# A change to a kernel

A Trainium2 kernel in raw Bass. Each change is traced through the code before it is run; then its result is given, and at the end why.

## The inputs

From the reference program:

~~~python
D_MODEL = 2048
BATCH = 1
SEQ = 256
DEPTH = 2
EPS = 1e-6
MLA_HEADS = 8
MLA_Q_RANK = 512
MLA_KV_RANK = 256
MLA_NOPE = 128
MLA_ROPE = 64
MLA_V = 128
MLA_OUT = MLA_HEADS * MLA_V
ROPE_BASE = 10000.0
Q_BLOCK = 128
SSD_HEADS = 8
SSD_HEAD_DIM = 64
SSD_GROUPS = 2
SSD_STATE = 128
SSD_CONV = 4
SSD_CHUNK = 128
SSD_INNER = SSD_HEADS * SSD_HEAD_DIM
SSD_CONV_DIM = SSD_INNER + 2 * SSD_GROUPS * SSD_STATE
GLA_HEADS = 4
GLA_HEAD_K = 64
GLA_HEAD_V = 128
GLA_GATE_RANK = 16
GLA_GATE_TAU = 16.0
GLA_CHUNK = 64
GLA_KD = GLA_HEADS * GLA_HEAD_K
GLA_VD = GLA_HEADS * GLA_HEAD_V
D_FF = 5632
FFN_CONV = 3
D_MIX = MLA_OUT + SSD_INNER + GLA_VD
IN_SIZES = (MLA_Q_RANK, MLA_KV_RANK, MLA_ROPE,
            SSD_INNER, SSD_CONV_DIM, SSD_HEADS,
            GLA_KD, GLA_KD, GLA_VD, GLA_GATE_RANK, GLA_VD)
D_IN = MLA_Q_RANK + MLA_KV_RANK + MLA_ROPE + SSD_INNER + SSD_CONV_DIM + SSD_HEADS + 2 * GLA_KD + 2 * GLA_VD + GLA_GATE_RANK
~~~

The reference program's inputs, by name, type and shape:

~~~text
x: float32 [1, 256, 2048]
attn_norm: float32 [2, 2048]
w_in: float32 [2, 2048, 3928]
mla_q_norm: float32 [2, 512]
mla_w_uq: float32 [2, 512, 1536]
mla_kv_norm: float32 [2, 256]
mla_w_ukv: float32 [2, 256, 2048]
ssd_conv_w: float32 [2, 4, 1024]
ssd_conv_b: float32 [2, 1024]
ssd_dt_bias: float32 [2, 8]
ssd_a_log: float32 [2, 8]
ssd_d: float32 [2, 8]
ssd_norm: float32 [2, 512]
gla_w_gk: float32 [2, 16, 256]
gla_b_gk: float32 [2, 256]
gla_norm: float32 [2, 128]
w_out: float32 [2, 2048, 2048]
ffn_norm: float32 [2, 2048]
ffn_w_gate: float32 [2, 2048, 5632]
ffn_w_up: float32 [2, 2048, 5632]
ffn_dw_w: float32 [2, 3, 5632]
ffn_dw_b: float32 [2, 5632]
ffn_w_down: float32 [2, 5632, 2048]
final_norm: float32 [2048]
~~~

## The kernel

This version passes the check below. Parts that the changes do not touch are left out, as marked.

~~~python
import numpy as np
import concourse.bass as bass
from concourse import mybir
from contextlib import ExitStack
F32 = mybir.dt.float32
F32R = mybir.dt.float32r
U8 = mybir.dt.uint8
ALU = mybir.AluOpType
ACT = mybir.ActivationFunctionType
AX = mybir.AxisListType
P = 128
D = 2048
T = 256
DEPTH = 2
EPS = 1e-6
KT = D // P
TP = T // P
HEADS_MLA, ROPE = 8, 64
SCALE = float((128 + 64) ** -0.5)
SSD_H, SSD_P, SSD_TAPS, XBC = 8, 64, 4, 8
GLA_CH = 64
GLA_TAU = 16.0
LEVELS = 6
FT = 44
HALF = FT // 2
FTAPS = 3
T_XBC, T_Z, T_CQ, T_CKV, T_GQ, T_GK, T_GV, T_GR, T_MIX = 0, 8, 12, 16, 18, 20, 22, 26, 30
IN_ORDER = [T_MIX, *range(T_XBC, T_XBC + 8), *range(T_GV, T_GV + 4), *range(T_GQ, T_GQ + 2), *range(T_GK, T_GK + 2),
            *range(T_CQ, T_CQ + 4), *range(T_CKV, T_CKV + 2), *range(T_Z, T_Z + 4), *range(T_GR, T_GR + 4)]
IN_TILES = 31
# ... lines 31 to 36 left out
OFFSET = CHUNK // PIECES
# ... lines 38 to 70 left out
C_UNUSED, C_FFN, C_QG, C_KVG, C_SSDG, C_DSK, C_GLAG, C_BGK = 0, 16, 32, 36, 38, 42, 46, 47
C_DTB, C_ALOG, C_CONV, C_CONVB, C_FW, C_FB, C_WGK = 49, 57, 65, 97, 105, 237, 281
NPAR = C_WGK + 256
K_ID, K_ONES, K_SWAP, K_TRI, K_COS, K_SIN, K_MASK = 0, 128, 256, 384, 512, 768, 1024
NCONST = K_MASK + 384
def build(nc, x_in, gains_in, params_in, consts_in, masks_in, front_in, out_in, gate_in, down_in, y_out):
    ctx = ExitStack()
    with ctx:
        def sb(name, shape, dt=F32, where=ctx):
            return where.enter_context(nc.sbuf_tensor(name, shape, dt))
# ... lines 81 to 84 left out
        par = sb("par", [P, NPAR])
        const = sb("const", [P, NCONST])
# ... lines 87 to 89 left out
        sqt = sb("sqt", [P, T])
# ... lines 91 to 98 stand in the diff
        with ExitStack() as second:
            dec = sb("dec", [P, TP, SSD_H, P], F32, second)
# ... lines 101 to 113 left out
        with ExitStack() as first:
# ... lines 115 to 122 stand in the diff
                dsx = sb("dsx", [P, SSD_H * SSD_P], F32, mixers)
            with ExitStack() as start:
                x_sq = sb("x_sq", [P, KT, T], F32, start)
# ... lines 126 to 135 left out
        ones = const[:, K_ONES:K_ONES + P]
        swap = const[:, K_SWAP:K_SWAP + P]
        tri = const[:, K_TRI:K_TRI + P]
# ... lines 139 to 142 left out
        bank = [ctx.enter_context(nc.psum_tensor(f"bank{i}", [P, 512], F32)) for i in range(8)]
        def scol(i, n=1):
            return small[:, i:i + n]
# ... lines 146 to 148 left out
        y_ssd = proj[:, T_XBC:T_XBC + 4, :]
# ... lines 150 to 156 left out
        qs = flat(proj[:, T_GQ:T_GQ + 2, :])
        ks = flat(proj[:, T_GK:T_GK + 2, :])
        kp = proj[:, T_CQ, :]
        ropet = proj[:, T_CQ + 1:T_CQ + 5, :]
# ... lines 161 to 171 stand in the diff
        s_consts_loaded = sem("consts_loaded")
        s_masks_set = sem("masks_set")
        s_params_loaded = sem("params_loaded")
        s_params_free = sem("params_free")
# ... lines 176 to 188 left out
        s_conv_step = sem("conv_step")
        s_conv_ready = sem("conv_ready")
        s_silu_ready = sem("silu_ready")
# ... lines 192 to 200 left out
        s_mla_rstd = sem("mla_rstd")
# ... lines 202 to 204 left out
        s_rope_swapped = sem("rope_swapped")
        s_k_rope = sem("k_rope")
        s_k_dup = sem("k_dup")
# ... lines 208 to 227 left out
        s_acum_ready = sem("acum_ready")
        s_acum_copied = sem("acum_copied")
# ... lines 230 to 241 left out
        s_y_gated = sem("y_gated")
        s_y_sq = sem("y_sq")
        s_y_sums = sem("y_sums")
        s_y_log = sem("y_log")
        s_y_rstd = sem("y_rstd")
        s_y_normed = sem("y_normed")
        s_y_hi = sem("y_hi")
        s_ssd_cat = sem("ssd_cat")
# ... lines 250 to 255 left out
        s_gl_diff = sem("gl_diff")
        s_gl_e = sem("gl_e")
# ... lines 258 to 260 left out
        s_gl_k = sem("gl_k")
# ... lines 262 to 267 left out
        s_gl_s = sem("gl_s")
# ... lines 269 to 271 left out
        s_gl_olog = sem("gl_olog")
        s_gl_orstd = sem("gl_orstd")
        s_gl_y = sem("gl_y")
        s_gl_hi = sem("gl_hi")
        s_gl_cat = sem("gl_cat")
        s_gl_scan = sem("gl_scan")
        s_final_ready = sem("final_ready")
        s_passed_act = sem("passed_act")
# ... lines 280 to 291 stand in the diff
        s_ssq_zeroed = sem("ssq_zeroed")
        raw_landed = [sem(f"raw_landed{i}") for i in range(RAW * PIECES)]
        bank_free = [sem(f"bank_free{i}") for i in range(4)]
        def mla_evac(engine, on_act, L, c0, c, piece):
# ... lines 296 to 298 left out
            copy = nc.scalar.copy if on_act else nc.vector.tensor_copy
# ... lines 300 to 314 left out
        def _(sp):
            sp.dma_start(gains[:], gains_in).then_inc(s_gains_loaded, 16)
            for k in range(4):
                at = slice(4 * k, 4 * k + 4)
                sp.dma_start(x[:, at, :], x_in[:, at, :]).then_inc(s_x_loaded[k], 16)
            def load(source, row, chunk, j, widths=WIDE, pieces=range(PIECES)):
                for piece in pieces:
                    sp.wait_ge(s_lo_ready, chunk * PIECES + (piece + 1))
                    first, n = widths[0] * piece, widths[piece]
                    sp.dma_start(raw[:, j % RAW, OFFSET * piece:OFFSET * piece + n],
                                 source[bass.ds(row, 1), :, first:first + n].rearrange("a p n -> p (a n)")
# ... lines 326 to 331 stand in the diff
                with sp.Fori(0, 4) as i:
# ... lines 333 to 341 left out
            for k in range(4):
                sp.wait_ge(s_final_ready, 4 * k + 4)
                sp.dma_start(y_out[:, 4 * k:4 * k + 4, :], x[:, 4 * k:4 * k + 4, :]).then_inc(s_y_stored, 16)
            sp.wait_ge(s_y_stored, 64)
        @block.gpsimd
        def _(pool):
# ... lines 348 to 366 stand in the diff
                act.wait_ge(raw_landed[PIECES * (j % RAW) + piece], quad * 32 + 16 * (j // RAW + 1))
                act.wait_ge(s_pieces_used, chunk * PIECES + (piece + 1))
                slot = slice(OFFSET * piece, OFFSET * piece + widths[piece])
                nc.scalar.copy(w_hi[:, j % SPLIT, slot], raw[:, j % RAW, slot]).then_inc(s_hi_ready, 1)
            def refresh(tile, nth, gain):
                act.wait_ge(s_x_ready, nth + 1)
                act.sem_inc(s_passed_act, 1)
                nc.scalar.activation(h_hi[:, bass.ds(tile, 1), :], x[:, bass.ds(tile, 1), :], ACT.Copy,
                                     scale=gain).then_inc(s_h_hi_ready, 1)
# ... lines 376 to 391 left out
            with act.Fori(0, DEPTH) as L:
# ... lines 393 to 412 left out
                for s in range(N_OUT):
# ... lines 414 to 420 left out
                        mla_evac(act, True, L, c0, s - N_MLA, 1)
# ... lines 422 to 427 stand in the diff
                        nc.scalar.activation(scol(48, 16), scol(32, 16), ACT.Ln, bias=1.0).then_inc(s_dt_log, 1)
                    if s == 7:
                        act.wait_ge(s_seg_ready, 4 * L + 2)
                        nc.scalar.activation(scol(128, 8), scol(120, 8), ACT.Exp).then_inc(s_ds_exp, 1)
                        nc.scalar.activation(dec[:, 0], dec[:, 0], ACT.Exp).then_inc(s_seg_exp, 1)
# ... lines 433 to 446 left out
                    if s == 11:
                        act.wait_ge(s_xs_t, 3 * (L + 1))
                        nc.scalar.copy(btok, bank[7][:, 0:256]).then_inc(s_btok_ready, 1)
                    if s == 14:
                        act.wait_ge(s_state_ready, L + 1)
                        nc.scalar.copy(sst, bank[5][:, :]).then_inc(s_state_copied, 1)
                        act.wait_ge(s_gl_v, L + 1)
# ... lines 454 to 465 stand in the diff
                    if s == 23:
# ... lines 467 to 474 stand in the diff
                        nc.scalar.activation(lat_rstd[:, 1, :], bank[3][:, T:2 * T], ACT.Ln, bias=eps[:], scale=1.0 / 256).then_inc(s_mla_log, 1)
                        act.wait_ge(s_mla_log, 2 * (L + 1))
                        nc.scalar.activation(lat_rstd, lat_rstd, ACT.Exp, scale=-0.5).then_inc(s_mla_rstd, 1)
                    if s == 27:
                        for k in range(6):
# ... lines 480 to 518 stand in the diff
                    if k - 2 in HEAD_AT:
# ... lines 520 to 574 left out
        def _(dve):
# ... lines 576 to 590 left out
            dve.sem_inc(s_lo_ready, RAW * PIECES)
            dve.sem_inc(s_params_free, 1)
            for b in range(4):
                dve.sem_inc(bank_free[b], 1)
            dve.wait_ge(s_gains_loaded, 16)
            for k in range(KT):
                dve.wait_ge(s_start_hi, k + 1)
# ... lines 598 to 603 stand in the diff
                def step(self, ins):
                    ins.then_inc(self.counted, 1)
                    self.n += 1
                def settle(self):
                    dve.wait_ge(self.counted, self.before + self.n)
            with dve.Fori(0, DEPTH) as L:
# ... lines 610 to 619 left out
                def take(s):
                    after_piece(s, 1)
                    nc.vector.tensor_tensor(proj[:, IN_ORDER[s], :], bank[s % 2][:, 0:T], rstd[:],
# ... lines 623 to 640 stand in the diff
                    for g in range(2):
# ... lines 642 to 651 left out
                        dve.sem_inc(s_seg_ready, 1)
                def level_distances(batch):
# ... lines 654 to 660 stand in the diff
                    settle()
                    dve.sem_inc(s_gl_diff, 1)
# ... lines 663 to 673 stand in the diff
                    for q in range(2):
                        dve.wait_ge(s_gl_lvl, 14 * L + 2 * e + q + 1)
                        if e:
                            dve.wait_ge(s_gl_put, 14 * L + 2 * e - 1 + q)
                        else:
                            dve.wait_ge(s_gl_zero, L + 1)
                        dve.sem_inc(s_passed_dve, 1)
                        nc.vector.copy_predicated(attn[:, q, :].rearrange("p (n t) -> p n t", n=4),
                                                  which.unsqueeze(1).to_broadcast([P, 4, P]),
                                                  bank[4 + 2 * (e % 2) + q][:, :].rearrange("p (n t) -> p n t", n=4)).then_inc(s_gl_put, 1)
# ... lines 684 to 723 left out
                for s in range(N_OUT):
# ... lines 725 to 730 left out
                        mla_evac(dve, False, L, c0, s - N_MLA, 0)
# ... lines 732 to 739 stand in the diff
                                                     par[:, C_DTB:C_DTB + 8].unsqueeze(1).to_broadcast([P, TP, 8]), ALU.add))
# ... lines 741 to 747 stand in the diff
                        settle()
# ... lines 749 to 752 left out
                        dve.wait_ge(s_a_ready, L + 1)
# ... lines 754 to 764 stand in the diff
                        segments(1)
                    if s == 9:
                        dve.wait_ge(s_gl_pre, L + 1)
                        for k in range(2):
                            step(nc.vector.tensor_scalar(g_raw[:, k * T:(k + 1) * T], bank[2][:, k * T:(k + 1) * T],
                                                         par[:, C_BGK + k:C_BGK + k + 1], None, ALU.add))
# ... lines 771 to 777 stand in the diff
                                                            op0=ALU.min, op1=ALU.subtract))
# ... lines 779 to 785 stand in the diff
                                                    scol(80 + 8 * c, 8).unsqueeze(2).to_broadcast([P, 8, SSD_P]),
# ... lines 787 to 802 left out
                    if s == 13:
                        dve.wait_ge(s_ea_exp, 2 * (L + 1))
                        for g in range(2):
                            nc.vector.tensor_tensor(cea[:, 4 * g:4 * g + 4, :], cea[:, 4 * g:4 * g + 4, :],
                                                    xc[:, 6 + g:7 + g, P:T].to_broadcast([P, 4, P]), ALU.mult).then_inc(s_cea_ready, 1)
                        level_distances(0)
                    if s == 14:
                        g_v = g_cum.rearrange("p (n b) -> p n b", b=GLA_CH)
                        step(nc.vector.tensor_tensor(kq[:, 0, :].rearrange("p (n b) -> p n b", b=GLA_CH),
                                                     g_v[:, :, GLA_CH - 1:GLA_CH].to_broadcast([P, 8, GLA_CH]), g_v, ALU.subtract))
                        step(nc.vector.tensor_copy(kq[:, 1, :], g_cum))
# ... lines 814 to 819 stand in the diff
                            step(nc.vector.scalar_tensor_tensor(out=y_ssd[:, k, :], in0=xc[:, k, :],
# ... lines 821 to 824 left out
                        dve.sem_inc(s_y_skip, 1)
                    if s == 17:
# ... lines 827 to 829 left out
                        nc.vector.tensor_tensor(kq[:, 0, :], kq[:, 0, :], ks, ALU.mult).then_inc(s_gl_kd, 1)
                        settle()
                        dve.wait_ge(s_gl_qs, L + 1)
                        nc.vector.tensor_tensor(kq[:, 1, :], kq[:, 1, :], qs, ALU.mult).then_inc(s_gl_qe, 1)
                        level_queries(0)
                    if s == 18:
# ... lines 836 to 855 stand in the diff
                        for first, n, which in ((T_CQ, 4, 0), (T_CKV, 2, 1)):
                            nc.vector.tensor_tensor(proj[:, first:first + n, :], proj[:, first:first + n, :],
# ... lines 858 to 866 stand in the diff
                        for k in range(6):
                            dve.wait_ge(s_mla_hi, 6 * L + k + 1)
                            nc.vector.scalar_tensor_tensor(out=cata_lo[:, k, :], in0=proj[:, T_CQ + k, :],
# ... lines 870 to 877 stand in the diff
                        step(nc.vector.tensor_tensor(ropet[0:64, 0, :], bank[3][0:64, 0:T], sin[0:64, :], ALU.mult))
                        step(nc.vector.tensor_tensor(kp[0:64, :], proj[0:64, T_MIX, :], cos[0:64, :], ALU.mult))
# ... lines 880 to 910 stand in the diff
                            step(nc.vector.tensor_tensor(ropet[:, 2 * b:2 * b + 2, :], bank[6 + b][:, :].rearrange("p (a t) -> p a t", a=2),
                                                         sin.unsqueeze(1).to_broadcast([P, 2, T]), ALU.mult))
# ... lines 913 to 923 stand in the diff
                    if k in HEAD_AT:
# ... lines 925 to 1037 left out
        def _(pe):
# ... lines 1039 to 1063 left out
            with pe.Fori(0, DEPTH) as L:
                c0 = L * CHUNKS
                mix = proj[:, T_MIX, :]
                def mla_chunk(c):
                    j = (N_MLA + c) % 4
                    for piece in range(PIECES):
                        piece_ready(c0 + N_MLA + c, piece)
                        for n, b in enumerate(mla_banks(c, piece)):
# ... lines 1072 to 1082 left out
                            else:
                                at = slice(n * P, n * P + P)
# ... lines 1085 to 1090 left out
                def gla_level(e):
                    for q in range(2):
# ... lines 1093 to 1099 stand in the diff
                                                    start=True, stop=True)
                        last.then_inc(s_gl_lvl, 1)
# ... lines 1102 to 1131 left out
                for s in range(N_OUT):
                    if s == 1:
                        pe.wait_ge(s_consts_loaded, 16)
                        norm_sums(L * 2 * KT)
                    if s == 2:
                        pe.wait_ge(s_in_taken, IN_TILES * L + 1)
                        pe.wait_ge(s_rstd_ready, 2 * L + 1)
                        pe.sem_inc(s_passed_pe, 1)
                        for c in range(TP):
# ... lines 1141 to 1152 stand in the diff
                    if s == 8:
# ... lines 1154 to 1157 left out
                    if s == 11:
                        pe.wait_ge(s_silu_ready, 3 * L + 1)
# ... lines 1160 to 1206 left out
                    if s == 20:
                        pe.wait_ge(s_gl_k, 2 * L + 1)
# ... lines 1209 to 1219 stand in the diff
                        gla_update(2)
                        for k in range(4):
                            nc.tensor.matmul(bank[3][:, 0:T], ones, lat_sq[:, k, :], start=k == 0, stop=k == 3)
                        for k in range(2):
# ... lines 1224 to 1242 stand in the diff
                            rows = slice(64 * q, 64 * q + 64)
                            for hp in range(2):
                                head = 2 * hp + q
                                for c in range(TP):
# ... lines 1247 to 1249 left out
                                    for n in (2 * c, 2 * c + 1):
                                        if n == 0:
                                            continue
                                        at = slice(hp * T + n * 64, hp * T + (n + 1) * 64)
# ... lines 1254 to 1270 stand in the diff
                            last.then_inc(s_rope_swapped, 1)
# ... lines 1272 to 1342 left out
    at = lambda start, n: order.extend(range(start, start + n))
# ... lines 1344 to 1347 left out
        mix = np.zeros((D, P), f)
# ... lines 1349 to 1420 left out
~~~

## The check

Each version is built for the chip and then run in the instruction-level simulator with its race detector on. The run must end, and the outputs must be finite and agree with the reference within bounds. A version can fail by a data race, a semaphore race, a deadlock, NaN or inf, wrong values, a read of memory that it has not written, or a refusal by the build. The simulator fills memory that was never written with NaN and refuses most reads of bytes that still belong to an earlier tile.

## Change 1, to the kernel above

~~~diff
--- before.py
+++ after.py
@@ -91,8 +91,13 @@
         rstd = sb("rstd", [P, T])
         eps = sb("eps", [P, 1])
         small = sb("small", [P, 256])
-        catb_hi = sb("catb_hi", [P, 8, T], F32R)
-        catb_lo = sb("catb_lo", [P, 8, T], F32R)
+        with ExitStack() as first:
+            catb_hi = sb("catb_hi", [P, 8, T], F32R, first)
+            catb_lo = sb("catb_lo", [P, 8, T], F32R, first)
+        with ExitStack() as second:
+            e_fine = sb("e_fine", [P, 3, 2 * T], F32, second)
+            q_fine = sb("q_fine", [P, 3, 2 * T], F32, second)
+        sb("catb_region", [P, 16 * T])
         with ExitStack() as first:
             cata_hi = sb("cata_hi", [P, 8, T], F32R, first)
             cata_lo = sb("cata_lo", [P, 8, T], F32R, first)
@@ -115,8 +120,8 @@
             proj = sb("proj", [P, IN_TILES, T], F32, first)
             with ExitStack() as mixers:
                 xc = sb("xc", [P, XBC, T], F32, mixers)
-                e3 = sb("e3", [P, 3, 2 * T], F32, mixers)
-                q3 = sb("q3", [P, 3, 2 * T], F32, mixers)
+                e_coarse = sb("e_coarse", [P, 3, 2 * T], F32, mixers)
+                q_coarse = sb("q_coarse", [P, 3, 2 * T], F32, mixers)
                 kq = sb("kq", [P, 2, 2 * T], F32, mixers)
                 attn = sb("attn", [P, 2, 4 * P], F32, mixers)
                 gm = sb("gm", [P, 4, P], F32, mixers)
@@ -161,11 +166,12 @@
         lat_sq = xc[:, 0:6, :]
         lat_rstd = xc[:, 6:8, :]
         kd_t = gm[:].rearrange("p (b h) n -> p b h n", b=TP)
-        g_raw, g_neg = e3[:, 0, :], e3[:, 1, :]
+        g_raw, g_neg = e_coarse[:, 0, :], e_coarse[:, 1, :]
         sum_rstd = dsx[:, 0:T]
-        o_sq = e3[:].rearrange("p a t -> p (a t)")[:, 0:1024].rearrange("p (a t) -> p a t", a=2)
-        o_rstd = q3[:].rearrange("p a t -> p (a t)")[:, 0:1024].rearrange("p (a t) -> p a t", a=2)
+        o_sq = e_coarse[:].rearrange("p a t -> p (a t)")[:, 0:1024].rearrange("p (a t) -> p a t", a=2)
+        o_rstd = q_coarse[:].rearrange("p a t -> p (a t)")[:, 0:1024].rearrange("p (a t) -> p a t", a=2)
         o_y = attn
+        e_levels, q_levels = (e_coarse, e_fine), (q_coarse, q_fine)
         def sem(name):
             return ctx.enter_context(nc.semaphore(name))
         s_x_loaded = [sem(f"x_loaded{i}") for i in range(4)]
@@ -280,12 +286,15 @@
         s_passed_dve = sem("passed_dve")
         s_passed_pe = sem("passed_pe")
         s_gains_loaded = sem("gains_loaded")
+        s_start_sq = sem("start_sq")
         s_start_sum = sem("start_sum")
+        s_passed_pool = sem("passed_pool")
         s_masks_loaded = sem("masks_loaded")
         s_start_hi = sem("start_hi")
         s_in_taken = sem("in_taken")
         s_y_skip = sem("y_skip")
         s_gl_kq = sem("gl_kq")
+        s_gl_oy = sem("gl_oy")
         s_gl_kqd = sem("gl_kqd")
         s_gl_kd = sem("gl_kd")
         s_gl_qe = sem("gl_qe")
@@ -326,6 +335,8 @@
                                  ).then_inc(raw_landed[PIECES * (j % RAW) + piece], 16)
             with sp.Fori(0, DEPTH) as L:
                 c0 = L * CHUNKS
+                sp.wait_ge(s_params_free, L + 1)
+                sp.dma_start(par[:], params_in[bass.ds(L, 1), :, :].rearrange("a p n -> p (a n)")).then_inc(s_params_loaded, 16)
                 with sp.Fori(0, 9) as i:
                     for j in range(4):
                         load(front_in, L * 36 + i * 4 + j, c0 + i * 4 + j, j)
@@ -348,19 +359,36 @@
             for k in range(4):
                 at = slice(4 * k, 4 * k + 4)
                 pool.wait_ge(s_x_loaded[k], 16)
-                nc.gpsimd.tensor_tensor(x_sq[:, at, :], x[:, at, :], x[:, at, :], ALU.mult).then_inc(s_start_sum, 1)
-            pool.dma_start(const[:], consts_in).then_inc(s_consts_loaded, 16)
+                nc.gpsimd.tensor_tensor(x_sq[:, at, :], x[:, at, :], x[:, at, :], ALU.mult).then_inc(s_start_sq, 1)
+                if k == 1:
+                    pool.dma_start(const[:], consts_in).then_inc(s_consts_loaded, 16)
             pool.dma_start(masks_raw[:], masks_in).then_inc(s_masks_loaded, 16)
-            for k, n in enumerate((8, 4, 2)):
-                pool.wait_ge(s_start_sum, 4 + k)
-                nc.gpsimd.tensor_tensor(x_sq[:, 0:n, :], x_sq[:, 0:n, :], x_sq[:, n:2 * n, :], ALU.add).then_inc(s_start_sum, 1)
-            pool.wait_ge(s_start_sum, 7)
+            pool.wait_ge(s_start_sq, 4)
+            nc.gpsimd.tensor_tensor(x_sq[:, 8:12, :], x_sq[:, 8:12, :], x_sq[:, 12:16, :], ALU.add).then_inc(s_start_sum, 1)
+            pool.wait_ge(s_start_sum, 2)
+            nc.gpsimd.tensor_tensor(x_sq[:, 0:4, :], x_sq[:, 0:4, :], x_sq[:, 8:12, :], ALU.add).then_inc(s_start_sum, 1)
+            pool.wait_ge(s_start_sum, 3)
+            nc.gpsimd.tensor_tensor(x_sq[:, 0:2, :], x_sq[:, 0:2, :], x_sq[:, 2:4, :], ALU.add).then_inc(s_start_sum, 1)
+            pool.wait_ge(s_start_sum, 4)
             nc.gpsimd.tensor_tensor(ssq[:], x_sq[:, 0, :], x_sq[:, 1, :], ALU.add).then_inc(s_ssq_added, 1)
             pool.wait_ge(s_masks_loaded, 16)
             nc.gpsimd.tensor_copy(masks[:], masks_raw[:]).then_inc(s_masks_set, 1)
             with pool.Fori(0, DEPTH) as L:
-                pool.wait_ge(s_params_free, L + 1)
-                pool.dma_start(par[:], params_in[bass.ds(L, 1), :, :].rearrange("a p n -> p (a n)")).then_inc(s_params_loaded, 16)
+                for t in range(XBC):
+                    pool.wait_ge(s_in_taken, IN_TILES * L + (t + 2))
+                    for k in range(SSD_TAPS):
+                        at = C_CONV + SSD_TAPS * t + SSD_TAPS - 1 - k
+                        tap = par[:, at:at + 1]
+                        if k:
+                            pool.wait_ge(s_conv_step, (L * XBC + t) * 3 + k)
+                        pool.sem_inc(s_passed_pool, 1)
+                        if k == 0:
+                            nc.gpsimd.tensor_scalar(xc[:, t, :], proj[:, t, :], tap, par[:, C_CONVB + t:C_CONVB + t + 1],
+                                                    ALU.mult, ALU.add).then_inc(s_conv_step, 1)
+                        else:
+                            nc.gpsimd.scalar_tensor_tensor(
+                                out=xc[:, t, k:T], in0=proj[:, t, 0:T - k], scalar=tap, in1=xc[:, t, k:T],
+                                op0=ALU.mult, op1=ALU.add).then_inc(s_conv_step if k < 3 else s_conv_ready, 1)
         @block.scalar
         def _(act):
             def hi(chunk, quad, j, piece, widths=WIDE):
@@ -422,6 +450,7 @@
                     if s == 2:
                         act.wait_ge(s_params_loaded, 16 * (L + 1))
                         nc.scalar.activation(scol(64, 8), par[:, C_ALOG:C_ALOG + 8], ACT.Exp).then_inc(s_neg_a, 1)
+                    if s == 3:
                         act.wait_ge(s_dt_abs, L + 1)
                         nc.scalar.activation(scol(32, 16), scol(16, 16), ACT.Exp).then_inc(s_dt_exp, 1)
                         act.wait_ge(s_dt_exp, L + 1)
@@ -454,12 +483,15 @@
                         for c in range(TP):
                             nc.scalar.copy(v_gla[:, c, :], bank[2 + c][:, :]).then_inc(s_gl_vcopied, 1)
                         act.wait_ge(s_gl_diff, 2 * L + 1)
-                        nc.scalar.activation(e3[:], e3[:], ACT.Exp, scale=1.0 / GLA_TAU).then_inc(s_gl_e, 1)
+                        nc.scalar.activation(e_coarse[:], e_coarse[:], ACT.Exp, scale=1.0 / GLA_TAU).then_inc(s_gl_e, 1)
                     if s == 15:
                         act.wait_ge(s_gl_kqd, L + 1)
                         nc.scalar.activation(kq[:], kq[:], ACT.Exp, scale=1.0 / GLA_TAU).then_inc(s_gl_kq, 1)
                         act.wait_ge(s_in_taken, IN_TILES * L + 15)
                         nc.scalar.activation(qs, qs, ACT.Copy, scale=GLA_CH ** -0.5).then_inc(s_gl_qs, 1)
+                    if s == 16:
+                        act.wait_ge(s_gl_diff, 2 * L + 2)
+                        nc.scalar.activation(e_fine[:], e_fine[:], ACT.Exp, scale=1.0 / GLA_TAU).then_inc(s_gl_e, 1)
                     if s == 19:
                         act.wait_ge(s_gl_kt, L + 1)
                         nc.scalar.copy(kd_t, bank[2][:, :].rearrange("p (b h n) -> p b h n", b=TP, h=2)).then_inc(s_gl_ktc, 1)
@@ -467,8 +499,6 @@
                         act.wait_ge(s_in_taken, IN_TILES * L + 23)
                         act.wait_ge(s_y_skip, L + 1)
                         nc.scalar.activation(lat_sq, proj[:, T_CQ:T_CQ + 6, :], ACT.Square).then_inc(s_mla_sq, 1)
-                        act.wait_ge(s_gl_diff, 2 * L + 2)
-                        nc.scalar.activation(e3[:], e3[:], ACT.Exp, scale=1.0 / GLA_TAU).then_inc(s_gl_e, 1)
                     if s == 25:
                         act.wait_ge(s_mla_sums, L + 1)
                         nc.scalar.activation(lat_rstd[:, 0, :], bank[3][:, 0:T], ACT.Ln, bias=eps[:], scale=1.0 / 512).then_inc(s_mla_log, 1)
@@ -480,39 +510,39 @@
                             act.wait_ge(s_mla_normed, 2 * L + (1 if k < 4 else 2))
                             nc.scalar.activation(cata_hi[:, k, :], proj[:, T_CQ + k, :], ACT.Copy,
                                                  scale=par[:, C_QG + k:C_QG + k + 1]).then_inc(s_mla_hi, 1)
-                        act.wait_ge(s_in_taken, IN_TILES * L + 27)
-                        nc.scalar.activation(z, z, ACT.Silu).then_inc(s_silu_ready, 1)
-                    if s == 28:
-                        act.wait_ge(s_y_gated, L + 1)
-                        nc.scalar.activation(z, y_ssd, ACT.Square).then_inc(s_y_sq, 1)
-                    if s == 30:
                         act.wait_ge(s_gl_o, L + 1)
                         for q in range(2):
                             nc.scalar.activation(o_sq[:, q, :], bank[4 + q][:, :], ACT.Square).then_inc(s_gl_osq, 1)
-                        act.wait_ge(s_in_taken, IN_TILES * (L + 1))
-                        nc.scalar.activation(proj[:, T_GR:T_GR + 4, :], proj[:, T_GR:T_GR + 4, :], ACT.Silu).then_inc(s_silu_ready, 1)
-                        act.wait_ge(s_y_sums, L + 1)
-                        nc.scalar.activation(sum_rstd, bank[2][:, 0:T], ACT.Ln, bias=eps[:], scale=1.0 / 512).then_inc(s_y_log, 1)
-                        act.wait_ge(s_y_log, L + 1)
-                        nc.scalar.activation(sum_rstd, sum_rstd, ACT.Exp, scale=-0.5).then_inc(s_y_rstd, 1)
-                    if s == 31:
-                        act.wait_ge(s_k_rope, L + 1)
-                        nc.scalar.copy(kp[64:128, :], kp[0:64, :]).then_inc(s_k_dup, 1)
-                        act.wait_ge(s_y_normed, L + 1)
-                        for k in range(4):
-                            nc.scalar.activation(catb_hi[:, k, :], y_ssd[:, k, :], ACT.Copy,
-                                                 scale=par[:, C_SSDG + k:C_SSDG + k + 1]).then_inc(s_y_hi, 1)
-                    if s == 32:
+                        act.wait_ge(s_in_taken, IN_TILES * L + 27)
+                        nc.scalar.activation(z, z, ACT.Silu).then_inc(s_silu_ready, 1)
+                    if s == 29:
                         act.wait_ge(s_gl_osum, L + 1)
                         for q in range(2):
                             nc.scalar.activation(o_rstd[:, q, :], bank[6 + q][:, :], ACT.Ln, bias=eps[:],
                                                  scale=1.0 / P).then_inc(s_gl_olog, 1)
                         act.wait_ge(s_gl_olog, 2 * (L + 1))
                         nc.scalar.activation(o_rstd, o_rstd, ACT.Exp, scale=-0.5).then_inc(s_gl_orstd, 1)
-                    if s == 34:
+                        act.wait_ge(s_y_gated, L + 1)
+                        nc.scalar.activation(z, y_ssd, ACT.Square).then_inc(s_y_sq, 1)
+                    if s == 30:
+                        act.wait_ge(s_in_taken, IN_TILES * (L + 1))
+                        nc.scalar.activation(proj[:, T_GR:T_GR + 4, :], proj[:, T_GR:T_GR + 4, :], ACT.Silu).then_inc(s_silu_ready, 1)
+                    if s == 31:
+                        act.wait_ge(s_k_rope, L + 1)
+                        nc.scalar.copy(kp[64:128, :], kp[0:64, :]).then_inc(s_k_dup, 1)
+                        act.wait_ge(s_y_sums, L + 1)
+                        nc.scalar.activation(sum_rstd, bank[6][:, 0:T], ACT.Ln, bias=eps[:], scale=1.0 / 512).then_inc(s_y_log, 1)
+                        act.wait_ge(s_y_log, L + 1)
+                        nc.scalar.activation(sum_rstd, sum_rstd, ACT.Exp, scale=-0.5).then_inc(s_y_rstd, 1)
+                    if s == 32:
                         act.wait_ge(s_gl_y, L + 1)
                         nc.scalar.copy(catb_hi[:, 4:8, :].rearrange("p (h q) t -> p q h t", q=2),
                                        o_y.rearrange("p q (h t) -> p q h t", h=2)).then_inc(s_gl_hi, 1)
+                    if s == 33:
+                        act.wait_ge(s_y_normed, L + 1)
+                        for k in range(4):
+                            nc.scalar.activation(catb_hi[:, k, :], y_ssd[:, k, :], ACT.Copy,
+                                                 scale=par[:, C_SSDG + k:C_SSDG + k + 1]).then_inc(s_y_hi, 1)
                 for k in range(2 * KT):
                     if k in HEAD_AT:
                         head_weights(HEAD_AT[k])
@@ -598,6 +628,8 @@
                 nc.vector.scalar_tensor_tensor(out=h_lo[:, k, :], in0=x[:, k, :], scalar=gains[:, k:k + 1],
                                                in1=h_hi[:, k, :].bitcast(F32), op0=ALU.mult,
                                                op1=ALU.subtract).then_inc(s_h_ready, 1)
+            dve.wait_ge(s_start_sq, 2)
+            nc.vector.tensor_tensor(x_sq[:, 0:4, :], x_sq[:, 0:4, :], x_sq[:, 4:8, :], ALU.add).then_inc(s_start_sum, 1)
             class Steps:
                 def __init__(self, counted, before):
                     self.counted, self.before, self.n = counted, before, 0
@@ -623,18 +655,6 @@
                                             ALU.mult).then_inc(bank_free[s % 2], 1)
                     dve.wait_ge(bank_free[s % 2], L * TURNS[s % 2] + (TURN["in", s] + 2))
                     dve.sem_inc(s_in_taken, 1)
-                def convolve(t):
-                    for k in range(SSD_TAPS):
-                        at = C_CONV + SSD_TAPS * t + SSD_TAPS - 1 - k
-                        tap = par[:, at:at + 1]
-                        if k == 0:
-                            nc.vector.tensor_scalar(xc[:, t, :], proj[:, t, :], tap, par[:, C_CONVB + t:C_CONVB + t + 1],
-                                                    ALU.mult, ALU.add).then_inc(s_conv_step, 1)
-                        else:
-                            dve.wait_ge(s_conv_step, (L * 8 + t) * 3 + k)
-                            nc.vector.scalar_tensor_tensor(
-                                out=xc[:, t, k:T], in0=proj[:, t, 0:T - k], scalar=tap, in1=xc[:, t, k:T],
-                                op0=ALU.mult, op1=ALU.add).then_inc(s_conv_step if k < 3 else s_conv_ready, 1)
                 two8 = lambda ap: ap.rearrange("p (c h) -> p c h", c=TP)
                 heads = lambda ap: ap.rearrange("p (h q) -> p h q", h=8)
                 def segments(c):
@@ -654,7 +674,7 @@
                     for e in range(3):
                         size = GLA_CH >> (3 * batch + e + 1)
                         g_v = g_cum.rearrange("p (n b) -> p n b", b=2 * size)
-                        e_v = e3[:, e, :].rearrange("p (n b) -> p n b", b=2 * size)
+                        e_v = e_levels[batch][:, e, :].rearrange("p (n b) -> p n b", b=2 * size)
                         ref = g_v[:, :, size - 1:size].to_broadcast([P, 2 * T // (2 * size), size])
                         step(nc.vector.tensor_tensor(e_v[:, :, size:], g_v[:, :, size:], ref, ALU.subtract))
                         step(nc.vector.tensor_tensor(e_v[:, :, :size], ref, g_v[:, :, :size], ALU.subtract))
@@ -663,11 +683,11 @@
                 def level_queries(batch):
                     dve.wait_ge(s_gl_e, 2 * L + batch + 1)
                     dve.wait_ge(s_gl_qs, L + 1)
-                    nc.vector.tensor_tensor(q3[:], e3[:], qs.unsqueeze(1).to_broadcast([P, 3, 2 * T]),
+                    nc.vector.tensor_tensor(q_levels[batch][:], e_levels[batch][:], qs.unsqueeze(1).to_broadcast([P, 3, 2 * T]),
                                             ALU.mult).then_inc(s_gl_q, 1)
                 def level_keys(batch):
                     dve.wait_ge(s_gl_q, 2 * L + batch + 1)
-                    nc.vector.tensor_tensor(e3[:], e3[:], ks.unsqueeze(1).to_broadcast([P, 3, 2 * T]),
+                    nc.vector.tensor_tensor(e_levels[batch][:], e_levels[batch][:], ks.unsqueeze(1).to_broadcast([P, 3, 2 * T]),
                                             ALU.mult).then_inc(s_gl_k, 1)
                 def place_level(e):
                     which = ident.bitcast(mybir.dt.int32) if e == 0 else masks[:, (e - 1) * P:e * P]
@@ -732,8 +752,6 @@
                     ahead(s, 1)
                     if s >= N_MLA:
                         mla_evac(dve, False, L, c0, s - N_MLA, 1)
-                    if 1 <= s <= 8:
-                        convolve(s - 1)
                     if s == 2:
                         dve.wait_ge(s_dt_t, L + 1)
                         step(nc.vector.tensor_tensor(two8(scol(0, 16)), two8(bank[4][:, 0:16]),
@@ -741,7 +759,7 @@
                         settle()
                         nc.vector.scalar_tensor_tensor(out=scol(16, 16), in0=scol(0, 16), scalar=-1.0, in1=scol(0, 16),
                                                        op0=ALU.mult, op1=ALU.min).then_inc(s_dt_abs, 1)
-                    if s == 3:
+                    if s == 4:
                         dve.wait_ge(s_dt_log, L + 1)
                         step(nc.vector.scalar_tensor_tensor(out=scol(80, 16), in0=scol(0, 16), scalar=0.0, in1=scol(48, 16),
                                                             op0=ALU.max, op1=ALU.add))
@@ -754,11 +772,10 @@
                         nc.vector.tensor_tensor(dec[:].rearrange("p c h t -> p (c h) t"),
                                                 scol(96, 16).unsqueeze(2).to_broadcast([P, 16, P]),
                                                 tri.unsqueeze(1).to_broadcast([P, 16, P]), ALU.mult).then_inc(s_ta_ready, 1)
-                    if s == 5:
+                    if s == 6:
                         dve.wait_ge(s_acum_ready, L + 1)
-                        nc.vector.tensor_copy(scol(144, 16), bank[4][:, 0:16]).then_inc(s_acum_copied, 1)
+                        nc.vector.tensor_copy(scol(144, 16), bank[3][:, 0:16]).then_inc(s_acum_copied, 1)
                         dve.wait_ge(s_acum_copied, L + 1)
-                    if s == 6:
                         dve.wait_ge(s_cumb_ready, 4 * L + 4)
                         segments(0)
                     if s == 7:
@@ -771,7 +788,7 @@
                         settle()
                         nc.vector.scalar_tensor_tensor(out=g_neg, in0=g_raw, scalar=-1.0, in1=g_raw,
                                                        op0=ALU.mult, op1=ALU.min).then_inc(s_gl_neg, 1)
-                    if s == 10:
+                    if s == 11:
                         dve.wait_ge(s_masks_set, 1)
                         dve.wait_ge(s_gl_log, L + 1)
                         step(nc.vector.scalar_tensor_tensor(out=g_raw, in0=g_raw, scalar=0.0, in1=g_neg,
@@ -779,7 +796,6 @@
                         settle()
                         nc.vector.tensor_tensor_scan(g_cum, keep, g_raw, 0.0, ALU.mult, ALU.add).then_inc(s_gl_scan, 1)
                         dve.wait_ge(s_gl_scan, L + 1)
-                    if s == 11:
                         dve.wait_ge(s_xs_t, 3 * (L + 1))
                         for c in range(TP):
                             nc.vector.tensor_tensor(heads(xdt[:, c, :]), heads(bank[5 + c][:, :]),
@@ -814,6 +830,8 @@
                         settle()
                         dve.sem_inc(s_gl_kqd, 1)
                         nc.vector.memset(attn[:], 0.0).then_inc(s_gl_zero, 1)
+                    if s == 15:
+                        level_distances(1)
                     if s == 16:
                         dve.wait_ge(s_y_ready, L + 1)
                         for k in range(4):
@@ -836,20 +854,16 @@
                         level_keys(0)
                     if s == 19:
                         place_level(0)
+                        level_queries(1)
                     if s == 20:
                         place_level(1)
-                    if s == 21:
-                        place_level(2)
-                        place_level(3)
-                    if s == 22:
-                        level_distances(1)
+                        level_keys(1)
+                    if 21 <= s <= 25:
+                        place_level(s - 19)
                     if s == 23:
                         gla_state(0)
                         gla_state(1)
-                    if s == 24:
-                        level_queries(1)
                     if s == 25:
-                        level_keys(1)
                         gla_state(2)
                     if s == 26:
                         dve.wait_ge(s_mla_rstd, L + 1)
@@ -858,9 +872,6 @@
                                                     lat_rstd[:, which:which + 1, :].to_broadcast([P, n, T]),
                                                     ALU.mult).then_inc(s_mla_normed, 1)
                         dve.wait_ge(s_mla_normed, 2 * (L + 1))
-                    if s == 27:
-                        place_level(4)
-                        place_level(5)
                     if s == 28:
                         dve.wait_ge(s_silu_ready, 3 * L + 2)
                         nc.vector.tensor_tensor(y_ssd, y_ssd, z, ALU.mult).then_inc(s_y_gated, 1)
@@ -870,8 +881,6 @@
                                                            scalar=par[:, C_QG + k:C_QG + k + 1],
                                                            in1=cata_hi[:, k, :].bitcast(F32), op0=ALU.mult,
                                                            op1=ALU.subtract).then_inc(s_mla_split, 1)
-                    if s == 29:
-                        place_level(6)
                     if s == 30:
                         dve.wait_ge(s_mla_split, 6 * (L + 1))
                         dve.wait_ge(s_rope_swapped, 3 * L + 1)
@@ -880,31 +889,30 @@
                         settle()
                         nc.vector.tensor_tensor(kp[0:64, :], kp[0:64, :], ropet[0:64, 0, :], ALU.add).then_inc(s_k_rope, 1)
                         dve.wait_ge(s_k_rope, L + 1)
-                        dve.wait_ge(s_y_rstd, L + 1)
-                        nc.vector.tensor_tensor(y_ssd, y_ssd, sum_rstd.unsqueeze(1).to_broadcast([P, 4, T]),
-                                                ALU.mult).then_inc(s_y_normed, 1)
-                    if s == 32:
-                        dve.wait_ge(s_y_normed, L + 1)
-                        for k in range(4):
-                            dve.wait_ge(s_y_hi, 4 * L + k + 1)
-                            nc.vector.scalar_tensor_tensor(out=catb_lo[:, k, :], in0=y_ssd[:, k, :],
-                                                           scalar=par[:, C_SSDG + k:C_SSDG + k + 1],
-                                                           in1=catb_hi[:, k, :].bitcast(F32), op0=ALU.mult,
-                                                           op1=ALU.subtract).then_inc(s_ssd_cat, 1)
-                    if s == 33:
-                        dve.wait_ge(s_silu_ready, 3 * (L + 1))
                         dve.wait_ge(s_gl_orstd, L + 1)
                         for q in range(2):
                             step(nc.vector.scalar_tensor_tensor(out=o_y[:, q, :], in0=bank[4 + q][:, :],
                                                                 scalar=par[:, C_GLAG:C_GLAG + 1], in1=o_rstd[:, q, :],
                                                                 op0=ALU.mult, op1=ALU.mult))
                         settle()
+                        dve.sem_inc(s_gl_oy, 1)
+                    if s == 31:
+                        dve.wait_ge(s_silu_ready, 3 * (L + 1))
                         for q in range(2):
                             pair = o_y[:, q, :].rearrange("p (h t) -> p h t", h=2)
                             step(nc.vector.tensor_tensor(
                                 pair, pair, proj[:, T_GR:T_GR + 4, :].rearrange("p (h q) t -> p q h t", q=2)[:, q], ALU.mult))
                         settle()
                         dve.sem_inc(s_gl_y, 1)
+                    if s == 32:
+                        dve.wait_ge(s_y_rstd, L + 1)
+                        nc.vector.tensor_tensor(y_ssd, y_ssd, sum_rstd.unsqueeze(1).to_broadcast([P, 4, T]),
+                                                ALU.mult).then_inc(s_y_normed, 1)
+                        dve.wait_ge(s_gl_hi, L + 1)
+                        nc.vector.tensor_tensor(catb_lo[:, 4:8, :].rearrange("p (h q) t -> p q h t", q=2),
+                                                o_y.rearrange("p q (h t) -> p q h t", h=2),
+                                                catb_hi[:, 4:8, :].rearrange("p (h q) t -> p q h t", q=2).bitcast(F32),
+                                                ALU.subtract).then_inc(s_gl_cat, 1)
                     if s == 34:
                         dve.wait_ge(s_rope_swapped, 3 * L + 3)
                         for b in range(2):
@@ -913,11 +921,13 @@
                         step(nc.vector.tensor_tensor(qp[:], qp[:], cos.unsqueeze(1).to_broadcast([P, 4, T]), ALU.mult))
                         settle()
                         nc.vector.tensor_tensor(qp[:], qp[:], ropet, ALU.add).then_inc(s_q_rope, 1)
-                        dve.wait_ge(s_gl_hi, L + 1)
-                        nc.vector.tensor_tensor(catb_lo[:, 4:8, :].rearrange("p (h q) t -> p q h t", q=2),
-                                                o_y.rearrange("p q (h t) -> p q h t", h=2),
-                                                catb_hi[:, 4:8, :].rearrange("p (h q) t -> p q h t", q=2).bitcast(F32),
-                                                ALU.subtract).then_inc(s_gl_cat, 1)
+                        dve.wait_ge(s_y_normed, L + 1)
+                        for k in range(4):
+                            dve.wait_ge(s_y_hi, 4 * L + k + 1)
+                            nc.vector.scalar_tensor_tensor(out=catb_lo[:, k, :], in0=y_ssd[:, k, :],
+                                                           scalar=par[:, C_SSDG + k:C_SSDG + k + 1],
+                                                           in1=catb_hi[:, k, :].bitcast(F32), op0=ALU.mult,
+                                                           op1=ALU.subtract).then_inc(s_ssd_cat, 1)
                 for k in range(2 * KT):
                     if k == 0:
                         nc.vector.memset(ssq[:], 0.0).then_inc(s_ssq_zeroed, 1)
@@ -1093,7 +1103,7 @@
                         if e >= 2:
                             pe.wait_ge(s_gl_put, 14 * L + 2 * (e - 2) + q + 1)
                         rows = slice(64 * q, 64 * q + 64)
-                        k_, q_ = (ks, qs) if e == 0 else (e3[:, (e - 1) % 3, :], q3[:, (e - 1) % 3, :])
+                        k_, q_ = (ks, qs) if e == 0 else (e_levels[(e - 1) // 3][:, (e - 1) % 3, :], q_levels[(e - 1) // 3][:, (e - 1) % 3, :])
                         for n in range(4):
                             at = slice(n * P, (n + 1) * P)
                             last = nc.tensor.matmul(bank[4 + 2 * (e % 2) + q][:, at], k_[rows, at], q_[rows, at],
@@ -1141,12 +1151,10 @@
                             last = nc.tensor.transpose(bank[4][:, 8 * c:8 * c + 8], mix[MIX_DT:MIX_DT + 8, c * P:(c + 1) * P],
                                                        ident[MIX_DT:MIX_DT + 8, MIX_DT:MIX_DT + 8])
                         last.then_inc(s_dt_t, 1)
-                    if s == 5:
+                    if s == 6:
                         pe.wait_ge(s_a_ready, L + 1)
-                        nc.tensor.matmul(bank[4][:, 0:16], tri, scol(96, 16), start=True, stop=True).then_inc(s_acum_ready, 1)
-                    if s == 6:
+                        nc.tensor.matmul(bank[3][:, 0:16], tri, scol(96, 16), start=True, stop=True).then_inc(s_acum_ready, 1)
                         pe.wait_ge(s_ta_ready, L + 1)
-                        pe.wait_ge(s_acum_copied, L + 1)
                         ta = dec[:].rearrange("p c h t -> p (c h t)")
                         for n, b in enumerate((5, 6, 7, 4)):
                             nc.tensor.matmul(bank[b][:, :], ones, ta[:, n * 512:(n + 1) * 512], start=True, stop=True).then_inc(s_cumb_ready, 1)
@@ -1209,11 +1217,15 @@
                         gla_level(1)
                     if s == 21:
                         gla_level(2)
+                    if s == 22:
                         gla_level(3)
-                    if s == 22:
                         pe.wait_ge(s_gl_ktc, L + 1)
                         gla_update(0)
                         gla_update(1)
+                    if 23 <= s <= 25:
+                        if s == 23:
+                            pe.wait_ge(s_gl_k, 2 * L + 2)
+                        gla_level(s - 19)
                     if s == 25:
                         pe.wait_ge(s_mla_sq, L + 1)
                         pe.wait_ge(s_gl_s, 3 * L + 2)
@@ -1224,19 +1236,6 @@
                             last = nc.tensor.matmul(bank[3][:, T:2 * T], ones, lat_sq[:, 4 + k, :], start=k == 0, stop=k == 1)
                         last.then_inc(s_mla_sums, 1)
                     if s == 27:
-                        pe.wait_ge(s_gl_k, 2 * L + 2)
-                        gla_level(4)
-                        gla_level(5)
-                    if s == 29:
-                        gla_level(6)
-                        pe.wait_ge(s_mla_rstd, L + 1)
-                        nc.tensor.matmul(bank[3][:, 0:T], swap[0:64, :], mix[0:64, :], start=True, stop=True).then_inc(s_rope_swapped, 1)
-                    if s == 30:
-                        pe.wait_ge(s_y_sq, L + 1)
-                        pe.wait_ge(s_gl_s, 3 * L + 3)
-                        for k in range(4):
-                            last = nc.tensor.matmul(bank[2][:, 0:T], ones, z[:, k, :], start=k == 0, stop=k == 3)
-                        last.then_inc(s_y_sums, 1)
                         pe.wait_ge(s_gl_put, 14 * (L + 1))
                         pe.wait_ge(s_gl_qe, L + 1)
                         for q in range(2):
@@ -1254,17 +1253,26 @@
                                         last = nc.tensor.matmul(bank[4 + q][:, at], st_gla[rows, n - 1, hp, :], kq[rows, 1, at],
                                                                 start=False, stop=n == 2 * c + 1)
                         last.then_inc(s_gl_o, 1)
-                    if s == 32:
+                    if s == 29:
                         pe.wait_ge(s_gl_osq, 2 * (L + 1))
                         for q in range(2):
                             last = nc.tensor.matmul(bank[6 + q][:, :], ones, o_sq[:, q, :], start=True, stop=True)
                         last.then_inc(s_gl_osum, 1)
-                        pe.wait_ge(s_y_rstd, L + 1)
+                        pe.wait_ge(s_mla_rstd, L + 1)
+                        nc.tensor.matmul(bank[3][:, 0:T], swap[0:64, :], mix[0:64, :], start=True, stop=True).then_inc(s_rope_swapped, 1)
+                    if s == 31:
+                        pe.wait_ge(s_y_sq, L + 1)
+                        pe.wait_ge(s_gl_olog, 2 * (L + 1))
+                        for k in range(4):
+                            last = nc.tensor.matmul(bank[6][:, 0:T], ones, z[:, k, :], start=k == 0, stop=k == 3)
+                        last.then_inc(s_y_sums, 1)
+                    if s == 32:
+                        pe.wait_ge(s_gl_s, 3 * L + 3)
                         pe.wait_ge(s_k_rope, L + 1)
                     if s == 33:
                         for b in range(2):
                             pe.wait_ge(bank_free[b], L * TURNS[b] + (TURN["mla", 0, b, b] + 2))
-                        pe.wait_ge(s_gl_olog, 2 * (L + 1))
+                        pe.wait_ge(s_y_rstd, L + 1)
                         for b in range(2):
                             for k in range(2):
                                 last = nc.tensor.matmul(bank[6 + b][:, k * T:(k + 1) * T], swap, qp[:, 2 * b + k, :], start=True, stop=True)
~~~

### Trace

1. Hunks in order.
- Space: `catb_hi`/`catb_lo` now share bytes with `e_fine`/`q_fine`; `catb_region` holds 16·256·4 = 16384 bytes. `e3`/`q3` become `e_coarse`/`q_coarse`, plus `e_levels`/`q_levels`.
- Semaphores `s_start_sq`, `s_passed_pool`, `s_gl_oy` are added.
- SP takes over the `par` DMA.
- Pool: start-up sum tree split with DVE; the convolution moves to Pool.
- ACT: dt exponent at s=3, `e_fine` Exp at s=16, later stages reordered.
- DVE: `convolve` removed, dt chain one step later, levels 2..6 at s=21..25, output stages reordered.
- PE: `acum` to `bank[3]` at s=6, levels respaced, GLA output from s=30 to s=27, y sums to `bank[6]`.

2. Space overlay. `e_fine` is 3·512·4 = 6144 bytes and `q_fine` the same, 12288 together, under 16384. `catb_hi` is bytes 0–8191 and `catb_lo` 8192–16383. Does a catb write meet a live `e_fine`? The last PE read is `gla_level(6)` at s=25; ACT writes `catb_hi` at s=32 after `s_gl_y`, which follows `s_gl_orstd`, `s_gl_osum`, `s_gl_osq`, `s_gl_o`. PE emits `s_gl_o` after the level read and MATMULs complete in order, so the overlay is ordered inside a layer.

3. Start-up tree. DVE adds 4:8 into 0:4 after `s_start_sq` 2 (Pool's k=0,1). Pool adds 12:16 into 8:12 after 4. Both increment `s_start_sum`, and `pool.wait_ge(s_start_sum, 2)` needs both. Then 0:4 += 8:12 makes 3, 0:2 += 2:4 makes 4, and `ssq` is tiles 0+1. All sixteen tiles are counted once, with waits between Pool instructions.

4. Convolution on Pool. For t=0, L=0: wait `s_in_taken` 2, k=0 makes `s_conv_step` 1, the k=1 wait is 1, k=2 waits 2, k=3 waits 3 and increments `s_conv_ready`. For t=7: base 21, waits 22, 23, 24. For L=1, t=0: base 24. IN_ORDER is T_MIX, then the eight XBC tiles, so t+2 taken tiles include tile t. All operands lie in SBUF, so the rule that GpSimd has no PSUM access is kept.

5. Does Pool read `par` before it lands? It has no wait on `s_params_loaded` of its own. The old DVE `convolve(0)` printed none either, so a DVE wait stands in omitted lines; whether it precedes the increment of `s_in_taken` to 2 is not visible. No finding can rest on it.

6. Can the `par` DMA on SP block? At L=0 `dve.sem_inc(s_params_free, 1)` satisfies the wait. The later increment is in omitted lines, so the L=1 wait cannot be traced.

7. dt chain. ACT s=3 waits `s_dt_abs` (DVE s=2), DVE s=4 waits `s_dt_log`, PE s=6 waits `s_a_ready` and writes `bank[3]`. Removing `s_acum_copied` on PE matters only if `bank[4]` still holds something unread: it now holds dt^T, read by DVE at s=2 and settled before the chain that leads to `s_a_ready`. The cumulative matmul into `bank[4]` is therefore safe.

8. Levels. `level_distances(1)` at s=15 raises `s_gl_diff` to 2L+2; ACT s=16 raises `s_gl_e` to 2L+2; `level_queries(1)` at s=19 and `level_keys(1)` at s=20 follow; PE s=23 waits `s_gl_k` 2L+2. Level 6 at PE s=25 needs put 14L+10 for q=1, given by `place_level(4)` at DVE s=23. Levels alternate banks 4/5 and 6/7 behind those puts. No wait is circular here.

9. GLA output, moved to PE s=27. The removed s=30 block held `pe.wait_ge(s_y_sq, L + 1)` and `pe.wait_ge(s_gl_s, 3 * L + 3)` ahead of it. The new block keeps `pe.wait_ge(s_gl_put, 14 * (L + 1))` and `pe.wait_ge(s_gl_qe, L + 1)`; the `s_gl_s` 3L+3 wait now stands at s=32.
The matmul reads `st_gla[rows, n - 1, hp, :]`. For c=0, n=1 reads state 0; for c=1, n=2 and 3 read states 1 and 2. Three calls `gla_state(0)`, `(1)`, `(2)` match the three increments of `s_gl_s` per layer. PE s=25 waits 3L+2, which covers states 0 and 1 only. What orders state 2?

10. On DVE at s=25 the order is `place_level(6)`, then `gla_state(2)`. For L=0, `place_level(6)` brings `s_gl_put` to 14, and only after it does `gla_state(2)` run. So a PE released by `s_gl_put` 14 has no guarantee about state 2. `s_gl_qe` comes from DVE s=17, earlier still.

11. Could the weight stream supply the order? Chunk 27 writes `bank[1]`, freed by `take(25)`, whose bank turn precedes the body of s=25. The split for a chunk comes through `ahead`, whose second-piece call `ahead(s, 1)` also precedes that body; its exact distance is in omitted lines. `take(s)` waits for chunk s on PE, so an ahead distance of two or more puts chunk 27's split at or before s=25's body, while a distance of one would put it in DVE iteration 26, after `gla_state(2)`. PE has no printed work at s=26 and, before the s=27 matmuls, no other printed wait that follows `gla_state(2)`. The omitted lines inside the c loop are not guessed at.

12. The engines are independent, the Trainium skill's overview says, and synchronize only through semaphores; time spent in chunks 26 and 27 is not an order. The read of `st_gla[:, 2]` at PE s=27 and its write by DVE s=25 have no printed edge.

13. Remaining stages. `o_sq` overwrites `e_coarse` after `s_gl_o`, past all level reads. `bank[6]` takes y sums after `s_gl_olog` 2(L+1), and q-rope overwrites it after `s_y_rstd`. DVE s=30 waits on ACT s=29, which waits on DVE s=28; ACT s=31 waits on PE s=31 and DVE s=30; DVE s=32 waits on ACT s=31. No cycle. `s_gl_oy` has no printed wait, which is harmless in the printed stages.

14. Weighing. Steps 5 and 6 stay open on unseen lines. Step 9 is a lost wait visible in the print: the moved matmul consumes state 2 while `s_gl_s` 3L+3 waits at s=32. It is met in layer 0. An unordered access is likelier than NaN or wrong values. The forecast is a data race on `st_gla`, with the reservation that the split distance in `ahead` might order it.

Verdict before the run: it fails with a data race (chance of passing: 27 in 100).

### Result

The version was refused by the build.

~~~text
ValueError: I-743: Engine Pool is invalid for TensorScalarPtr instruction. Must be DVE. A scalar_tensor_tensor runs only on the Vector engine (DVE), and the compiler refuses the program. Use nc.vector.scalar_tensor_tensor
  line 1425, in kernel: build(nc, *args)
  line 357, in build: @block.gpsimd
  line 389, in _: nc.gpsimd.scalar_tensor_tensor(
~~~

## Trying a fix

Message I-743 names engine Pool and the call `nc.gpsimd.scalar_tensor_tensor(` at line 389: that operation may run only on the Vector engine. The change moved the convolution to Pool, and its taps k = 1, 2, 3 use this call; the tap k = 0 uses `tensor_scalar` just before and was accepted. Step 4 checked memory and counts, not the instruction. No other Pool call of this kind is printed. A repair on Pool needs a product, room for it and an add. `e_fine` and `q_fine` are idle until DVE reaches s = 15. Taps 1 and 2 can share one slot, since `s_conv_step` counts their adds; for tap 3 each tile gets its own slot: 8 + 1 = 9 of 12. The product needs its own semaphore, and the `par` read gets a wait. Returning the work to DVE would undo the change.

~~~diff
--- before.py
+++ after.py
@@ -290,4 +290,5 @@
         s_start_sum = sem("start_sum")
         s_passed_pool = sem("passed_pool")
+        s_conv_mul = sem("conv_mul")
         s_masks_loaded = sem("masks_loaded")
         s_start_hi = sem("start_hi")
@@ -375,4 +376,5 @@
             nc.gpsimd.tensor_copy(masks[:], masks_raw[:]).then_inc(s_masks_set, 1)
             with pool.Fori(0, DEPTH) as L:
+                pool.wait_ge(s_params_loaded, 16 * (L + 1))
                 for t in range(XBC):
                     pool.wait_ge(s_in_taken, IN_TILES * L + (t + 2))
@@ -387,7 +389,11 @@
                                                     ALU.mult, ALU.add).then_inc(s_conv_step, 1)
                         else:
-                            nc.gpsimd.scalar_tensor_tensor(
-                                out=xc[:, t, k:T], in0=proj[:, t, 0:T - k], scalar=tap, in1=xc[:, t, k:T],
-                                op0=ALU.mult, op1=ALU.add).then_inc(s_conv_step if k < 3 else s_conv_ready, 1)
+                            n = t if k == 3 else XBC
+                            first = n % 2 * T
+                            term = (e_fine, q_fine)[n // 6][:, n % 6 // 2, first + k:first + T]
+                            nc.gpsimd.tensor_scalar(term, proj[:, t, 0:T - k], tap, None, ALU.mult).then_inc(s_conv_mul, 1)
+                            pool.wait_ge(s_conv_mul, (L * XBC + t) * 3 + k)
+                            nc.gpsimd.tensor_tensor(xc[:, t, k:T], xc[:, t, k:T], term,
+                                                    ALU.add).then_inc(s_conv_step if k < 3 else s_conv_ready, 1)
         @block.scalar
         def _(act):
~~~

The refused call is gone, and each add waits for its product and the previous add. Counts stay 3 on `s_conv_step` and 1 on `s_conv_ready` per tile; the product count is 24 per layer. Slots 0 to 8 fit in the two tensors, and PE has finished the previous layer's `catb` reads before `s_in_taken` lets Pool write. New risks are one more semaphore and the Pool product form. The unordered read of `st_gla` from step 9, hidden so far by the build, weighs most. Chance of passing: 50 in 100.

The patched version failed with a data race.

~~~text
RaceCondition: Single-core race (core 0)
READ(proj) without proper synchronization with prior op WRITE(proj) which is DVE instruction #188, but this READ is only synchronized with DVE instructions through #187.
Prior Instruction I-4219 : DVE TensorScalarPtr wait:S[gl_u]>=R[DVE_tmp_4216] out=[dt.float32@proj_set+1536:[[7936, 64], [1, 128]]] in=[dt.float32@proj_set+1280:[[7936, 64], [1, 128]], dt.float32@small_set+178:[[256, 64], [1, 1]], dt.float32@bank2_set:[[512, 64], [1, 128]]] op0=AluOpType.mult reverse0=False op1=AluOpType.add reverse1=False apply_transpose=False is_tensor_scalar_addr=False is_scalar_tensor_tensor=True is_tensor_tensor_scan=False negate_second_output=False  update:S[vec_step]++1
[cut]
~~~

### A second try, on top of the first

The first fault is gone: the build accepts the Pool convolution, and another fault that it hid now shows. The prior instruction writes `proj` at float 1536, 64 rows by 128, from float 1280 and `bank2`, and waits on `gl_u`. States are 2·128 = 256 floats apart, so this is likely state 2 of `st_gla`, written by `gla_state(2)` at DVE s = 25. Steps 9 and 10 found it. The reader is cut off; it is likely the PE matmul on `st_gla[rows, n - 1, hp, :]`, now at s = 27 behind `s_gl_put` 14(L+1). `place_level(6)` raises that before `gla_state(2)` starts, which fits DVE #187 covered and #188 not. The change left `pe.wait_ge(s_gl_s, 3 * L + 3)` at s = 32. The wait must stand before the moved matmuls.

~~~diff
--- before.py
+++ after.py
@@ -1243,4 +1243,5 @@
                         last.then_inc(s_mla_sums, 1)
                     if s == 27:
+                        pe.wait_ge(s_gl_s, 3 * L + 3)
                         pe.wait_ge(s_gl_put, 14 * (L + 1))
                         pe.wait_ge(s_gl_qe, L + 1)
~~~

The third count of `s_gl_s` per layer follows the state 2 writes, as the kernel before the change relied on, so every state is ordered before the output matmuls. No deadlock follows: `gla_state(2)` needs `gla_update(2)`, which PE issues at s = 25. The later wait at s = 32 stays and is already met. The remaining risk is a further race in the reordered output stages or in the Pool scratch slots, which this run may not have reached. Chance of passing: 72 in 100.

The patched version passed the check.

The run confirms both repairs together, though not on a chip. The patch cures the refusal and the race. Each Pool tap after the first costs two instructions instead of one, and PE may no longer start the output matmuls while `gla_state(2)` runs. "The product needs its own semaphore" is too strong: `s_conv_step` with larger counts could serve. The `par` wait rested on left-out lines, and so did two orders that the Pool scratch needs: the previous layer's `catb` reads before it, and DVE's writes at s = 15 after it. The matmul that reads `st_gla` is printed, but the message cuts off the reader, and the place of `st_gla` and the body of `gla_state` are left out. No run shows that the `par` wait is needed, and the kept wait at `s == 32` is redundant.

## Why change 1 failed

The deciding rule comes from the message: a `scalar_tensor_tensor` runs only on the Vector engine. Before the change the same operation stood as `nc.vector.scalar_tensor_tensor`, on the engine that the message requires.

The second fault falls under the rule that step 12 took from the Trainium skill: only semaphores order the engines. A wait on `s_gl_put` covers DVE's work up to that increment and nothing after it. Before the change the wait for the third `s_gl_s` stood at `s == 30`, ahead of the output matmuls.

On a chip. The build refuses this version, so no program exists and nothing reaches a chip.

The trace in hindsight. Step 4 stopped short. It counted the semaphore correctly and closed with "All operands lie in SBUF, so the rule that GpSimd has no PSUM access is kept". It tested where the operands lie but never whether Pool accepts the instruction. The diff removes the `nc.vector.scalar_tensor_tensor` of `convolve` and adds `nc.gpsimd.scalar_tensor_tensor` on Pool, and Pool's earlier printed compute calls were only `tensor_tensor` and `tensor_copy`. That new operation on Pool called for an engine check.

Step 14 weighed only ordering and never build legality, so its forecast was a data race where the result was a refusal by the build. The suspicion of steps 9 to 12 was a separate fault and a real one: once the build accepted the kernel, the race on `proj` appeared, and the patched version, with the third `s_gl_s` awaited ahead of the read, passed. The puts and level counts of step 8 recount correctly.

To carry over. When a change moves a compute instruction from the Vector engine to Pool, check first that Pool accepts that very instruction, not only that its operands lie in SBUF: the build refuses `scalar_tensor_tensor` there. A refusal also hides later faults, so a lost wait found in the trace still has to be mended.
